# A change to a kernel

A Trainium2 kernel in Tile for eight cores. Each change is traced through the code before it is run; then its result is given, and at the end why.

## The inputs

From the reference program:

~~~python
D_MODEL = 2048
BATCH = 1
SEQ = 256
DEPTH = 1
GRID_W = 64
CTX_LEN = 256
MLA_HEADS = 8
Q_LORA = 512
KV_LORA = 256
NOPE_DIM = 128
ROPE_DIM = 64
V_DIM = 128
QK_DIM = NOPE_DIM + ROPE_DIM
ROPE_THETA = 10000.0
Q_BLOCK = 128
CHUNK = 128
SGU_GROUPS = 8
SGU_WIDTH = 1024
SGU_GROUP_DIM = SGU_WIDTH // SGU_GROUPS
D_FF = ((8 * D_MODEL // 3 + 255) // 256) * 256
N_BRANCH = 2
N_MOD = 6
EPS = 1e-6
OFF_KVC = Q_LORA
OFF_U = OFF_KVC + KV_LORA + ROPE_DIM
OFF_V = OFF_U + SGU_WIDTH
OFF_GATE = OFF_V + SGU_WIDTH
IN_COLS = OFF_GATE + N_BRANCH * D_MODEL
kernel_name = "hybrid_mla_sgu_prefix_dit_block"
_first_inputs = setup_float32
_narrow_inputs = setup_float32
~~~

The reference program's inputs, by name, type and shape, before any split over the cores:

~~~text
x: bfloat16 [1, 256, 2048]
c: bfloat16 [1, 2048]
ctx: bfloat16 [1, 256, 2048]
c_ctx: bfloat16 [2048]
w_mod: bfloat16 [1, 2048, 12288]
b_mod: bfloat16 [1, 12288]
norm1_g: bfloat16 [1, 2048]
w_in: bfloat16 [1, 2048, 6976]
q_norm_g: bfloat16 [1, 512]
kv_norm_g: bfloat16 [1, 256]
w_uq: bfloat16 [1, 512, 1536]
w_ukv: bfloat16 [1, 256, 2048]
qk_norm_q: bfloat16 [1, 192]
qk_norm_k: bfloat16 [1, 192]
sgu_norm_g: bfloat16 [1, 1024]
sgu_norm_b: bfloat16 [1, 1024]
w_spatial: bfloat16 [1, 8, 128, 128]
b_spatial: bfloat16 [1, 8, 128]
w_br_attn: bfloat16 [1, 1024, 2048]
w_br_sgu: bfloat16 [1, 1024, 2048]
w_out: bfloat16 [1, 2048, 2048]
norm2_g: bfloat16 [1, 2048]
w_ffn_in: bfloat16 [1, 2048, 11264]
w_ffn_out: bfloat16 [1, 5632, 2048]
~~~

## The kernel

This version passes the check below. Parts that the changes do not touch are left out, as marked.

~~~python
import contextlib
import ml_dtypes
import numpy as np
from concourse import bass, mybir
F32 = mybir.dt.float32
BF = mybir.dt.bfloat16
ALU = mybir.AluOpType
AF = mybir.ActivationFunctionType
AX = mybir.AxisListType
G8 = [list(range(8))]
EPS = 1e-6
WINDOW = 1100 * 1024
ALL = ("core_a", "core_b", "hbm")
def input_shard_spec():
    return {
        "x": (None, None, ALL),
        "ctx": (None, None, ALL),
        "w_uq": (None, None, ALL),
        "w_ukv": (None, None, ALL),
        "w_spatial": (None, ALL, None, None),
        "b_spatial": (None, ALL, None),
        "sgu_norm_g": (None, ALL),
        "sgu_norm_b": (None, ALL),
        "w_br_attn": (None, None, ALL),
        "w_br_sgu": (None, None, ALL),
        "w_out": (None, None, ALL),
        "norm1_g": (None, ALL),
        "norm2_g": (None, ALL),
        "w_ffn_out": (None, None, ALL),
    }
def _tables():
    freqs = 10000.0 ** (-np.arange(16) / 16.0)
    tab = np.zeros((2, 2, 2, 16, 64))
    for part, pos in ((0, np.arange(4)), (1, np.arange(64))):
        ang = freqs[:, None] * pos[None, :]
        tab[0, part, :, :, :len(pos)] = np.cos(ang)
        tab[1, part, 0, :, :len(pos)] = -np.sin(ang)
        tab[1, part, 1, :, :len(pos)] = np.sin(ang)
    return tab.reshape(128, 64).astype(np.float32), np.eye(128).astype(ml_dtypes.bfloat16)
def kernel(tc, ins, outs):
    nc = tc.nc
    out = outs[0]
    V, S, P, PE = nc.vector, nc.scalar, nc.gpsimd, nc.tensor
    rope_np, const_np = _tables()
    rope_d = nc.inline_tensor(rope_np, name="rope_tab")
    const_d = nc.inline_tensor(const_np, name="const_tab")
    with contextlib.ExitStack() as es:
        es.enter_context(tc.manual_schedule())
        pool = es.enter_context(tc.sbuf_pool(name="sb", bufs=1))
        wp = es.enter_context(tc.sbuf_pool(name="wt", bufs=1))
        tp = es.enter_context(tc.sbuf_pool(name="tp", bufs=8))
        pm = es.enter_context(tc.psum_pool(name="pm", bufs=5))
        ps = es.enter_context(tc.psum_pool(name="ps", bufs=3))
        def sb(name, shape, dt=BF):
            return pool.tile(shape, dt, name=name)
        def wt(name, shape, offset):
            return wp.tile(shape, BF, name=name, offset=offset)
        cnt = [0]
        def tmp(shape, dt=BF):
            cnt[0] += 1
            return tp.tile(shape, dt, name=f"tmp{cnt[0]}", tag="tmp")
        def mmt(shape, dt=F32):
            cnt[0] += 1
            return pm.tile(shape, dt, name=f"mm{cnt[0]}", tag="mm")
        def smt(shape, dt=F32):
            cnt[0] += 1
            return ps.tile(shape, dt, name=f"sm{cnt[0]}", tag="sm")
        loads = []
        def load(dst, src, nbytes=131072, after=None):
            ins = nc.sync.dma_start(out=dst, in_=src)
            total = nbytes
            dep = mybir.DependencyInfo(mybir.DependencyClass.Sync, mybir.DependencyReason.DATA)
            for name, n in reversed(loads):
                total += n
                if total > WINDOW:
                    tc.add_manual_dep(ins.ins, name, dep, reason="load window")
                    break
            if after is not None:
                tc.add_manual_dep(ins.ins, after.ins.name, dep, reason="behind the exchange")
            loads.append((ins.ins.name, nbytes))
            return ins
        warm_in = sb("warm_in", [128, 512])
        V.memset(warm_in[:], 0.0)
        def warm(n):
            pw_ = smt([128, 512])
            for _ in range(n):
                PE.matmul(pw_[:], lhsT=warm_in[:, 0:128], rhs=warm_in[:], start=True, stop=True)
        RA, RB, RC, RD = 0, 16384, 45056, 67584
        ss_all = sb("ss_all", [128, 8, 4], F32)
        lrecv = [sb(f"lrecv{e}", [128, 8, n]) for e, n in enumerate((160, 128))]
        lat_all = [sb(f"lat_all{e}", [128, 8, n]) for e, n in enumerate((160, 128))]
        hx_all = sb("hx_all", [128, 8, 512])
        vs_all = sb("vs_all", [128, 8, 4], F32)
        os_all = sb("os_all", [128, 2, 8, 256])
        oT_all, sT_all = os_all[:, 0], os_all[:, 1]
        m_all = sb("m_all", [128, 2, 8, 256])
        y_all = sb("y_all", [128, 2, 8, 264])
        y2_all = sb("y2_all", [128, 8, 1], F32)
        f_c0 = hx_all
        f_c1, f_t = [], []
        for n0, buf in ((1024, os_all), (2048, m_all)):
            flat = buf[:].rearrange("p a r f -> p (a r f)")
            f_c1.append((flat[:, 0:n0].rearrange("p (r f) -> p r f", r=8),
                         flat[:, n0:3072].rearrange("p (r f) -> p r f", r=8)))
            f_t.append(flat[:, 3072:3584].rearrange("p (i f) -> p i f", i=4))
        fin = y_all[:, :, :, 0:256]
        vecs = sb("vecs", [25, 128])
        P.memset(vecs[:], 0.0)
# ... lines 109 to 120 left out
        pid = nc.sync.partition_id()
        S.dma_start(out=xs[:], in_=ins["x"][0].rearrange("(t p) f -> p t f", p=128))
        S.dma_start(out=cs[:], in_=ins["ctx"][0].rearrange("(t p) f -> p t f", p=128))
        S.dma_start(out=cT[:, 0, :], in_=ins["c"][0].rearrange("(p j) -> p j", p=128))
        S.dma_start(out=cT[:, 1, :], in_=ins["c_ctx"].rearrange("(p j) -> p j", p=128))
        gqn = sb("gqn", [128, 4])
        P.dma_start(out=const[:, 0:128], in_=const_d[:, :])
        for r0, n, w, src in (
            (0, 2, 128, ins["norm1_g"][0].rearrange("(r n) -> r n", n=128)),
            (2, 2, 128, ins["norm2_g"][0].rearrange("(r n) -> r n", n=128)),
            (8, 2, 128, ins["kv_norm_g"][0].rearrange("(r n) -> r n", n=128)),
            (10, 1, 128, ins["qk_norm_q"][0:1, 0:128]),
            (11, 1, 128, ins["qk_norm_k"][0:1, 0:128]),
            (12, 1, 64, ins["qk_norm_q"][0:1, 128:192]),
        ):
            P.dma_start(out=vecs[r0:r0 + n, 0:w], in_=src)
        P.dma_start(out=gqn[:], in_=ins["q_norm_g"][0].rearrange("(p j) -> p j", p=128))
        wm1 = wt("wm1", [128, 16, 2, 256], RA)
        j0 = 0
        for nj in (4, 4, 4, 4):
            for i in range(2):
                load(wm1[:, j0:j0 + nj, i, :], wm_v[:, j0:j0 + nj, i, bass.ds(pid * 256, 256)], 65536 * nj)
            j0 += nj
            if j0 == 8:
                load(vecs[13:25, :],
                     ins["b_mod"][0].rearrange("(i n) -> i n", i=6)[:, bass.ds(pid * 256, 256)]
                     .rearrange("i (b n) -> i b n", n=128), 6144)
        wl = wt("wl", [128, 2, 832], RB + 24576)
        for j in range(2):
            load(wl[:, j, :], ins["w_in"][0, bass.ds(pid * 256 + 128 * j, 128), 0:832], 212992)
        win = wt("win", [128, 16, 768], RB)
        win_v = ins["w_in"][0].rearrange("(j p) n -> p j n", p=128)
        def load_win(c0, n, base, step, jn, after=None, qs=(0, 1, 2, 3)):
            for q in qs:
                load(win[:, q * jn:(q + 1) * jn, c0:c0 + n],
                     win_v[:, q * jn:(q + 1) * jn, bass.ds(pid * step + base, n)], 262144, after)
        wuq = sb("wuq", [128, 4, 192])
        wukv = sb("wukv", [128, 2, 256])
        load(wuq[:], ins["w_uq"][0].rearrange("(p j) n -> p j n", p=128), 196608)
        load(wukv[:], ins["w_ukv"][0].rearrange("(j p) n -> p j n", p=128))
        load_win(128, 128, 1856, 128, 4, None, (0,))
        wsp = sb("wsp", [128, 128])
        bsp = sb("bsp", [1, 128])
        bsg = sb("bsg", [1, 128])
        ones = sb("ones", [128, 128])
        V.memset(ones[:], 1.0)
        ones32 = sb("ones32", [128, 128], F32)
        V.memset(ones32[:], 1.0)
        mhalf = sb("mhalf", [128, 4], F32)
        V.memset(mhalf[:], -0.5)
        def rsqrt_small(dst, src, n):
            P.tensor_tensor(dst, src, mhalf[:, 0:n], op=ALU.pow)
        with tc.collective(
            replica_groups=G8, sems=26,
            shared_outs=[t[:] for t in (ss_all, *lrecv, *lat_all, hx_all, vs_all, os_all, m_all, y_all, y2_all)],
        ) as cc:
            sems = list(cc.sems)
            mark = sb("mark", [1, 1], F32)
            def allgather(dst, src, pattern="R p f -> S p R f", marked=False):
                sem = sems.pop(0)
                inc = cc.remote_dma_broadcast_einops(dst, src, remote_sem=sem, repeat=pattern)
                cc.wait_inc(sem, inc, acquire=[dst])
                if marked:
                    return P.memset(mark[:], 0.0)
            def alltoall(dst, src, marked=False):
                sem = sems.pop(0)
                inc = cc.remote_dma_broadcast_einops(dst, src, remote_sem=sem, rearrange="R p S f -> S p R f")
                cc.wait_inc(sem, inc, acquire=[dst])
                if marked:
                    return P.memset(mark[:], 0.0)
            ss = sb("ss", [128, 4], F32)
            for t in range(2):
                S.activation(tmp([128, 256])[:], xs[:, t, :], AF.Square, accum_out=ss[:, t:t + 1])
                S.activation(tmp([128, 256])[:], cs[:, t, :], AF.Square, accum_out=ss[:, 2 + t:3 + t])
            allgather(ss_all[:], ss[:])
            th = sb("th", [128, 2, 16], F32)
            S.activation(th[:], cT[:], AF.Tanh, scale=0.5)
# ... lines 198 to 201 left out
            for g in range(4):
                p = slice(32 * g, 32 * g + 32)
                if g % 2 == 0:
                    src = rtab[p, 0:4].rearrange("p (a o) -> p a o", o=1)
                else:
                    src = rtab[p, :].rearrange("p (o n) -> p o n", o=1)
                S.copy(rope[p, :].rearrange("p (a n) -> p a n", a=4), src.broadcast_to([32, 4, 64]))
            for g in range(2):
                p = slice(64 * g, 64 * g + 64)
# ... lines 211 to 241 left out
            def mod_part1(js, blocks=(0, 1)):
                for j in js:
                    for i in blocks:
                        for b in range(2):
                            PE.matmul(pmod[:, 2 * i + b, :], lhsT=wm1[:, j, i, 128 * b:128 * b + 128], rhs=sc[:, j, :],
                                      start=(j == 0 and i == 0 and b == 0), stop=(j == 15), skip_group_check=True)
# ... lines 248 to 277 left out
            def latent(e, s0, k, c0, eng):
                pl = mmt([128, 2, 256])
                for s in range(2):
                    for j in range(2):
                        cols = slice(512 + 128 * s, 640 + 128 * s) if e == 0 else slice(c0 + s, 512, 4)
                        PE.matmul(pl[:, s, :], lhsT=wl[:, j, cols], rhs=h[:, k, j, :],
                                  start=(s == 0 and j == 0), stop=(j == 1), skip_group_check=True)
                eng(part[e][:, :, s0:s0 + 2, :].rearrange("p S s i -> p s S i"),
                    pl[:].rearrange("p s (S i) -> p s S i", i=32))
            latent(0, 0, 0, 0, V.tensor_copy)
            latent(0, 2, 1, 0, S.copy)
            pl = mmt([128, 256])
            for k in range(2):
                for j in range(2):
                    PE.matmul(pl[64 * k:64 * k + 64, :], lhsT=wl[:, j, 768:832], rhs=h[:, k, j, :],
                              start=(j == 0), stop=(j == 1), skip_group_check=True)
            V.tensor_copy(part[0][:, :, 4, :], pl[:].rearrange("p (S i) -> p S i", i=32))
            alltoall(lrecv[0][:], part[0][:].rearrange("p S s i -> p S (s i)"))
            latent(1, 0, 0, 0, S.copy)
            latent(1, 2, 0, 2, V.tensor_copy)
            trig = alltoall(lrecv[1][:], part[1][:].rearrange("p S s i -> p S (s i)"), marked=True)
            load_win(128, 128, 1856, 128, 4, trig, (1, 2))
            S.activation(tmp([128, 1], F32)[:], mhalf[:, 0:1], AF.Gelu)
            xT = sb("xT", [128, 2, 256])
            pt = smt([128, 2, 256], BF)
            for j in range(2):
                for t in range(2):
                    PE.transpose(pt[:, j, 128 * t:128 * t + 128], xs[:, t, 128 * j:128 * j + 128], ident)
            V.tensor_copy(xT[:], pt[:])
            ident32 = sb("ident32", [128, 128], F32)
            V.tensor_copy(ident32[:], ident)
            gqk = sb("gqk", [128, 1], F32)
            V.tensor_tensor(gqk[:], vec[:, 10:11], vec[:, 11:12], op=ALU.mult)
            tq = sb("tq", [128, 256], F32)
            V.tensor_scalar_mul(tq[:], rope[:, 0:256], gq2[:, 0:1])
            pv2 = smt([128, 2], BF)
            PE.transpose(pv2[:], vecs2[:], ident[0:2, 0:2])
            vec2 = sb("vec2", [128, 2])
# ... lines 316 to 332 left out
                    V.tensor_copy(wr_out[:, :, b, hh, :], wr_in[:, :, b, 1 - hh, :])
            for j in range(2):
                V.tensor_scalar_mul(wkv[:, j, :], wukv[:, j, :], vec[:, 8 + j:9 + j])
            warm(1)
            lat = [sb(f"lat{e}", [128, n]) for e, n in enumerate((160, 128))]
            pls = mmt([128, 288])
            pvv = mmt([128, 2, 128])
            vg = sb("vg", [128, 2, 128], F32)
            vst = sb("vst", [128, 4], F32)
            def hchunk(k):
                return hx_all[:, k // 2, 256 * (k % 2):256 * (k % 2) + 256]
            def v_part(q):
                for t in range(2):
                    for k in range(4 * q, 4 * q + 4):
                        PE.matmul(pvv[:, t, :], lhsT=hchunk(k)[:, 128 * t:128 * t + 128], rhs=win[:, k, 128:256],
                                  start=(t == 0 and k == 0), stop=(k == 15), skip_group_check=True)
            trigs = []
            for e, c in ((0, slice(0, 160)), (1, slice(160, 288))):
                for r in range(8):
                    PE.matmul(pls[:, c], lhsT=ident, rhs=lrecv[e][:, r, :], start=(e == 0 and r == 0), stop=(r == 7),
                              skip_group_check=True)
                S.copy(lat[e][:], pls[:, c])
                trigs.append(allgather(lat_all[e][:], lat[e][:], marked=True))
                if e == 0:
                    load_win(128, 128, 1856, 128, 4, trigs[0], (3,))
                    v_part(0)
            trig = trigs[1]
            load_win(0, 128, 832, 128, 4, trig)
            load(wsp[:], ins["w_spatial"][0, 0], 65536)
            load(bsp[:], ins["b_spatial"][0], 1024)
            load(bsg[:], ins["sgu_norm_b"][0:1, :], 256)
            load_win(256, 256, 2880, 256, 4)
            load_win(512, 256, 4928, 256, 4)
            def slot(s, n=1):
                buf, s = (lat_all[0], s - 4) if s >= 4 else (lat_all[1], s)
                return buf[:, :, 32 * s:32 * (s + n)].rearrange("p R (s i) -> p s R i", i=32)
            kf = sb("kf", [128, 3, 128], F32)
            V.tensor_scalar_mul(kf[:, 0:2, :], rope[:].rearrange("p (t n) -> p t n", t=2), gk2[:, 0:1])
            V.tensor_scalar_mul(kf[:, 2, :], ones32[:], gk2[:, 0:1])
            wba = wt("wba", [128, 8, 256], RC + 14336)
            wbs = wt("wbs", [128, 8, 256], RC + 18432)
            wo = wt("wo", [128, 16, 256], RD)
            wm20 = wt("wm20", [128, 16, 2, 256], RA)
            blocks = {2: wm20[:, :, 0, :], 4: wm20[:, :, 1, :], 3: wt("wm23", [128, 16, 256], RC)[:],
                      5: sb("wm25", [128, 16, 256])[:]}
            last_mod = []
            def load_mod(i, after=None, qs=range(4)):
                for q in qs:
                    last_mod.append(load(blocks[i][:, 4 * q:4 * q + 4, :], wm_v[:, 4 * q:4 * q + 4, i, bass.ds(pid * 256, 256)],
                                         262144, after))
            def load_rows(w, nm, nj, qs=None, after=None):
                for q in qs or range(nj // 4):
                    load(w[:, 4 * q:4 * q + 4, :],
                         ins[nm][0].rearrange("(j p) n -> p j n", p=128)[:, 4 * q:4 * q + 4, :], 262144, after)
            load_mod(2)
            load_mod(4)
            load_rows(wba, "w_br_attn", 8)
            load_rows(wbs, "w_br_sgu", 8)
            load_rows(wo, "w_out", 16, range(1))
            gt = sb("gt", [128, 4, 256])
            def gate(b):
                pg = mmt([128, 256])
                for k in range(16):
                    PE.matmul(pg[:], lhsT=win[:, k, 256 + 128 * b:384 + 128 * b], rhs=hchunk(k),
                              start=(k == 0), stop=(k == 15))
                return lambda: S.activation(gt[:, b, :], pg[:], AF.Tanh, scale=0.5)
            def u_part():
                pu = smt([128, 256])
                for k in range(16):
                    PE.matmul(pu[:], lhsT=win[:, k, 0:128], rhs=hchunk(k), start=(k == 0), stop=(k == 15))
                return pu
            m2 = sb("m2", [128, 8], F32)
            def mod2(i, j0=0, j1=16, pm2=None):
                pm2 = pm2 or smt([128, 2])
                for j in range(j0, j1):
                    for b in range(2):
                        PE.matmul(pm2[:, b:b + 1], lhsT=blocks[i][:, j, 128 * b:128 * b + 128],
                                  rhs=sc[:, j, 0:1], start=(j == 0 and b == 0), stop=(j == 15), skip_group_check=True)
                if j1 == 16:
                    V.tensor_tensor(m2[:, 2 * i - 4:2 * i - 2], pm2[:], vec[:, 13 + 2 * i:15 + 2 * i], op=ALU.add)
                return pm2
            kvl = sb("kvl", [128, 4, 256])
            krl = sb("krl", [128, 256])
            skv = tmp([128, 5, 256])
            sqc = tmp([128, 4, 256])
            V.tensor_copy(kvl[:].rearrange("p s (R i) -> p s R i", i=32), slot(4, 4))
            V.tensor_copy(krl[:].rearrange("p (R i) -> p R i", i=32), slot(8)[:, 0])
            V.tensor_tensor(skv[:, 4, :], krl[:], krl[:], op=ALU.mult)
            V.tensor_tensor(skv[:, 0:4, :], kvl[:], kvl[:], op=ALU.mult)
            pqnr = mmt([128, 2, 256])
            pqn, pqr = pqnr[:, 0, :], pqnr[:, 1, :]
            v_part(1)
            pkv = [mmt([128, 2, 256]) for _ in range(2)]
            for t in range(4):
                for j in range(2):
                    PE.matmul(pkv[t // 2][:, t % 2, :], lhsT=kvl[:, 2 * (t // 2) + j, 128 * (t % 2):128 * (t % 2) + 128],
                              rhs=wkv[:, j, :], start=(t % 2 == 0 and j == 0), stop=(j == 1), skip_group_check=True)
            pst = smt([128, 2, 4])
            for t in range(4):
                c = slice(128 * (t % 2), 128 * (t % 2) + 128)
                PE.matmul(pst[:, 1, t:t + 1], lhsT=skv[:, 4, c], rhs=const[:, 384 + t // 2:385 + t // 2],
                          start=(t == 0), stop=True, skip_group_check=True)
                for j in range(2):
                    PE.matmul(pst[:, 0, t:t + 1], lhsT=skv[:, 2 * (t // 2) + j, c], rhs=ones[:, 0:1],
                              start=False, stop=(j == 1), skip_group_check=True)
            pkf = smt([128, 3, 128])
            for t in range(3):
                PE.transpose(pkf[:, t, :], kf[:, t, :], ident32[:])
            pkr = mmt([128, 4, 128])
            for t in range(4):
                g = t // 2
                PE.matmul(pkr[:, t, :], lhsT=krl[:, 128 * (t % 2):128 * (t % 2) + 128],
                          rhs=const[:, 128 + 128 * g:256 + 128 * g], start=(t == 0), stop=True, skip_group_check=True)
            v_part(2)
            v_part(3)
            for j in range(4):
                PE.matmul(pqn, lhsT=wq[:, j, 0:128], rhs=slot(j)[:, 0], start=(j == 0), stop=(j == 3),
                          skip_group_check=True)
            for j in range(4):
                PE.matmul(pqr, lhsT=wq[:, j, 128:256], rhs=slot(j)[:, 0], start=False, stop=(j == 3),
                          skip_group_check=True)
            s1 = sb("s1", [128, 4], F32)
            for t in range(4):
                S.activation(tmp([128, 128])[:], pkv[t // 2][:, t % 2, 0:128], AF.Square, accum_out=s1[:, t:t + 1])
            S.activation(sqc[:].rearrange("p s (R i) -> p s R i", i=32), slot(0, 4), AF.Square)
            for t in range(2):
                S.activation(vg[:, t, :], pvv[:, t, :], AF.Gelu, accum_out=vst[:, t:t + 1])
            for t in range(2):
                S.activation(tmp([128, 128])[:], vg[:, t, :], AF.Square, accum_out=vst[:, 2 + t:3 + t])
            sqn = tmp([128, 256])
            sqr = tmp([64, 256])
            S.activation(sqn[:], pqn, AF.Square)
            S.activation(sqr[:], pqnr[0:64, 1, :], AF.Square)
            tk = sb("tk", [128, 3, 2, 64], F32)
            V.tensor_copy(tk[:].rearrange("p t a d -> p t (a d)"), pkf[:])
            gkr = tk[:, 2, 0, :]
            d0 = sb("d0", [128, 4], F32)
            V.tensor_scalar(d0[:], pst[:, 0, :], 1.0 / 256, EPS, op0=ALU.mult, op1=ALU.add)
            rkv = sb("rkv", [128, 4], F32)
            rsqrt_small(rkv[:], d0[:], 4)
            i0 = sb("i0", [128, 4], F32)
            V.reciprocal(i0[:], d0[:])
            qn = sb("qn", [128, 256])
            qr = sb("qr", [128, 256])
            V.tensor_tensor(i0[:], i0[:], s1[:], op=ALU.mult)
            d1 = sb("d1", [128, 4], F32)
            V.tensor_tensor(d1[:], i0[:], pst[:, 1, :], op=ALU.add)
            V.tensor_scalar(d1[:], d1[:], 1.0 / 192, EPS, op0=ALU.mult, op1=ALU.add)
            rk = sb("rk", [128, 4], F32)
            rsqrt_small(rk[:], d1[:], 4)
            kr0 = tmp([128, 4, 64], F32)
            kr1 = tmp([128, 2, 64], F32)
            V.tensor_tensor(kr0[:, 0:2, :], pkr[:, 0:2, 0:64], tk[:, 0:2, 0, :], op=ALU.mult)
            V.tensor_tensor(kr1[:], pkr[:, 0:2, 64:128], tk[:, 0:2, 1, :], op=ALU.mult)
            for t in range(2):
                V.tensor_tensor(kr0[:, 2 + t, :], pkr[:, 2 + t, 0:64], gkr, op=ALU.mult)
            V.tensor_tensor(kr0[:, 0:2, :], kr0[:, 0:2, :], kr1[:], op=ALU.add)
            V.tensor_scalar_mul(qn[:], pqn, gqk[:, 0:1])
            V.tensor_tensor(qr[:], pqr, tq[:], op=ALU.mult)
            rkn = sb("rkn", [128, 4], F32)
            V.tensor_tensor(rkn[:], rk[:], rkv[:], op=ALU.mult)
            allgather(vs_all[:], vst[:])
            pu = u_part()
            pq = smt([128, 4])
            for t in range(2):
                c = slice(128 * t, 128 * t + 128)
                PE.matmul(pq[:, t:t + 1], lhsT=sqn[:, c], rhs=ones[:, 0:1], start=(t == 0), stop=False,
                          skip_group_check=True)
                PE.matmul(pq[:, t:t + 1], lhsT=sqr[:, c], rhs=ones[0:64, 0:1], start=False, stop=True,
                          skip_group_check=True)
                for j in range(4):
                    PE.matmul(pq[:, 2 + t:3 + t], lhsT=sqc[:, j, c], rhs=ones[:, 0:1], start=False, stop=(j == 3),
                              skip_group_check=True)
            knt = tmp([128, 4, 128])
            krt = tmp([128, 4, 128])
            vv = sb("vv", [128, 4, 128])
            for t in range(4):
                if t % 2 == 0:
                    V.tensor_scalar_mul(knt[:, t, :], pkv[t // 2][:, t % 2, 0:128], rkn[:, t:t + 1])
# ... lines 512 to 514 left out
                kd = krt[:, t, :].rearrange("p (a d) -> p a d", a=2)
                ks = kr0[:, t:t + 1, :].broadcast_to([128, 2, 64])
                if t % 2 == 0:
                    V.tensor_scalar_mul(kd, ks, rk[:, t:t + 1])
                else:
                    S.activation(kd, ks, AF.Copy, scale=rk[:, t:t + 1])
            ug = sb("ug", [128, 256], F32)
            S.activation(ug[:], pu[:], AF.Gelu)
            rq = sb("rq", [128, 2], F32)
            e2 = sb("e2", [128, 2], F32)
            V.tensor_scalar(e2[:], pq[:, 2:4], EPS / 512, EPS * EPS, op0=ALU.mult, op1=ALU.add)
            V.scalar_tensor_tensor(rq[:], pq[:, 0:2], 1.0 / 192, e2[:], op0=ALU.mult, op1=ALU.add)
            rsqrt_small(rq[:], rq[:], 2)
            for t in range(4):
# ... lines 529 to 531 left out
            warm(3)
            ptr = [smt([128, 4, 128], BF) for _ in range(2)]
            for src, dst in ((knt, ptr[0]), (krt, ptr[1])):
                for t in range(4):
                    PE.transpose(dst[:, t, :], src[:, t, :], ident)
            S.copy(kn[:].rearrange("p (t c) -> p t c", t=4), ptr[0][:])
            V.tensor_copy(kr[:].rearrange("p (t c) -> p t c", t=4), ptr[1][:])
            S.activation(tmp([128, 1], F32)[:], mhalf[:, 0:1], AF.Exp)
            V.tensor_scalar_mul(rq[:], rq[:], 192.0 ** -0.5)
            pT = sb("pT", [128, 4, 256])
            psc = []
            for t in range(2):
                c = slice(128 * t, 128 * t + 128)
                sc_ = mmt([128, 512])
                PE.matmul(sc_[:], lhsT=qn[:, c], rhs=kn[:], start=True, stop=False)
                PE.matmul(sc_[:], lhsT=qr[:, c], rhs=kr[:], start=False, stop=True)
                psc.append(sc_)
            pw = smt([128, 128], BF)
            PE.transpose(pw[:], wsp[:], ident)
            gate_done = [gate(0), gate(1)]
            mx = [sb(f"mx{t}", [128, 1], F32) for t in range(2)]
# ... lines 553 to 555 left out
            dg = [sb(f"dg{t}", [128, 128]) for t in range(2)]
            pr = [tmp([128, 512]) for t in range(2)]
            for t in range(2):
                V.reduce_max(mx[t][:], psc[t][:], axis=AX.X)
# ... lines 560 to 587 left out
            for t in range(2):
                p_ = mmt([128, 4, 128])
                for kb in range(4):
                    PE.matmul(p_[:, kb, :], lhsT=pr[t][:, 128 * kb:128 * kb + 128], rhs=dg[t][:], start=(kb == 0),
                              stop=True, skip_group_check=True)
                ppt.append(p_)
            S.copy(pT[:, :, 0:128], ppt[0][:])
            V.tensor_copy(pT[:, :, 128:256], ppt[1][:])
            pbs = smt([128, 128])
            PE.matmul(pbs[:], lhsT=bs32[:, 0, :], rhs=bs32[:, 1, :], start=True, stop=False)
            PE.matmul(pbs[:], lhsT=ones[0:1, :], rhs=bsp[0:1, :], start=False, stop=True)
            mod2(2)
            po = mmt([128, 256])
            for t in range(2):
                c = slice(128 * t, 128 * t + 128)
                for kb in range(4):
                    PE.matmul(po[:, c], lhsT=vv[:, kb, :], rhs=pT[:, kb, c], start=(t == 0 and kb == 0), stop=(kb == 3),
                              skip_group_check=True)
            oT = sb("oT", [128, 256])
            V.tensor_copy(oT[:], po[:])
            allgather(oT_all, oT[:])
            ugg = sb("ugg", [128, 256], F32)
            ugb = sb("ugb", [128, 2, 128], F32)
            V.tensor_scalar_mul(ugg[:], ug[:], gk2[:, 1:2])
            V.tensor_tensor(ugb[:], ug[:].rearrange("p (t n) -> p t n", t=2),
                            pbs[:].rearrange("p (o n) -> p o n", o=1).broadcast_to([128, 2, 128]), op=ALU.mult)
            for g in gate_done:
                g()
            pmx = mmt([128, 256])
            for t in range(2):
                c = slice(128 * t, 128 * t + 128)
                PE.matmul(pmx[:, c], lhsT=vn[:, t, :], rhs=wsT[:], start=(t == 0), stop=True, skip_group_check=True)
            sT = sb("sT", [128, 256])
            st32 = tmp([128, 256], F32)
            V.tensor_tensor(st32[:], pmx[:], ugg[:], op=ALU.mult)
            V.tensor_tensor(sT[:], st32[:], ugb[:].rearrange("p t n -> p (t n)"), op=ALU.add)
            trig = allgather(sT_all, sT[:], marked=True)
            load_rows(wo, "w_out", 16, range(1, 4), trig)
            load_mod(3, None, range(1))
            gate(2)()
# ... lines 628 to 632 left out
            for th in range(2):
# ... lines 634 to 651 left out
                else:
# ... lines 653 to 655 left out
                    wfo = wt("wfo", [128, 44, 256], RC)
                    def load_ffn(q0, q1, after):
                        for c0, n, jn, qs in ((0, 256, 4, q0), (256, 448, 2, q1)):
                            for q in qs:
                                for hf in range(2):
                                    load(wfi[:, jn * q:jn * q + jn, 704 * hf + c0:704 * hf + c0 + n],
                                         wfi_v[:, jn * q:jn * q + jn, bass.ds(pid * 704 + 5632 * hf + c0, n)],
                                         256 * n * jn, after)
# ... lines 664 to 670 left out
            def sumsq(sq):
                p2 = smt([128, 1])
                for b in range(2):
                    PE.matmul(p2[:], lhsT=sq[:, b, :], rhs=ones[:, 0:1], start=(b == 0), stop=(b == 1))
                return p2
# ... lines 676 to 706 left out
            def transpose_xn(t):
                px = smt([128, 256])
                for b in range(2):
                    PE.transpose(px[:, 128 * b:128 * b + 128], xn[:, b, 128 * t:128 * t + 128], ident32[:])
                S.copy(xnt[:, t, :], px[:])
# ... lines 712 to 715 left out
            def act_dst(j, th):
                if j < 2:
                    return act_c0[:, j, 128 * th:128 * th + 128]
                return act_c1[th][:, j - 2, :] if j < 5 else act_t[th][:]
            drs = [sb(f"dr{th}", [128, 128], F32) for th in range(2)]
            def norm2_stats(th):
                r2c = sb(f"r2c{th}", [128, 1], F32)
                src = y_all[:, 1, :, 130:132] if th == 0 else y2_all[:]
                V.reduce_sum(r2c[:], src, axis=AX.XY)
                V.tensor_scalar(r2c[:], r2c[:], 1.0 / 2048, EPS, op0=ALU.mult, op1=ALU.add)
                rsqrt_small(r2c[:], r2c[:], 1)
                V.tensor_scalar_mul(drs[th][:], ident32[:], r2c[:, 0:1])
            def norm2(th):
                pr2 = smt([128, 128])
                PE.matmul(pr2[:], lhsT=ones32[:], rhs=drs[th][:], start=True, stop=True)
                S.copy(r2[:, th, :], pr2[:])
            def w_a(j, k):
                return wfi[:, k, 128 * j:128 * j + 128]
            def w_b(j, k):
                return wfi[:, k, 704 + 128 * j:832 + 128 * j]
            def w_t(j, k):
                return w5[:, k, :]
            class Block:
                def __init__(self, cols, th):
                    self.cols, self.th, self.N, self.per = cols, th, 128 + th, 4 - th
                    self.banks = []
                    for g in range(0, len(cols), self.per):
                        self.banks.append(mmt([128, min(self.per, len(cols) - g), self.N]))
                def view(self, e):
                    return self.banks[e // self.per][:, e % self.per, :]
                def run(self, k0, k1):
                    for k in range(k0, k1):
                        rhs = y_all[:, self.th, k // 2, 132 * (k % 2):132 * (k % 2) + self.N]
                        for e, (w, j) in enumerate(self.cols):
                            PE.matmul(self.view(e), lhsT=w(j, k), rhs=rhs, start=(k == 0 and e % self.per == 0),
                                      stop=(k == 15), skip_group_check=True)
                def evict(self, sh):
                    self.sh, self.out, th = sh, [], self.th
                    for g, bank in enumerate(self.banks):
                        n = bank.shape[1]
                        if th == 1:
                            V.tensor_copy(sh[:, self.per * g:self.per * g + n], bank[:, :, 128])
                        o = tmp([128, n, 128], F32)
                        V.tensor_tensor(o[:], bank[:, :, 0:128], r2[:, th:th + 1, :].broadcast_to([128, n, 128]),
                                        op=ALU.mult)
                        self.out.append(o)
# ... lines 762 to 786 left out
            def s2():
                p2 = sumsq(sq2)
                t_ = sb("s21", [128, 1], F32)
                V.tensor_copy(t_[:], p2[:])
                return t_[:]
# ... lines 792 to 821 left out
            wo_v = ins["w_ffn_out"][0].rearrange("(R x) n -> x R n", R=8)
            def load_wfo(js, after=None):
                for j in js:
                    for g in range(2):
                        load(wfo[:, 8 * j + 4 * g:8 * j + 4 * g + 4, :], wo_v[128 * j:128 * j + 128, 4 * g:4 * g + 4, :],
                             262144, after)
# ... lines 828 to 848 left out
            tc.add_manual_dep(cc.last_trigger.ins, last_mod[-2].ins.name,
# ... lines 850 to 854 left out
            pf.update({(0, e): mmt([128, 128]) for e in range(2)})
            def ffn_out(t, tiles, rs_=None, es_=None):
                for j in tiles:
                    for r in rs_ or range(8 if j < 5 else 4):
# ... lines 859 to 888 left out
            def finish(t, c, acc, last):
                gg = tmp([128, 128], F32)
                V.tensor_tensor(gg[:], acc, g2r[:, c], op=ALU.mult)
                V.tensor_tensor(fo[:, t, c], gg[:], xnt[:, t, c], op=ALU.add)
                allgather(fin[:, t, :, c], fo[:, t, c])
                if last:
                    nc.sync.dma_start(out=out[0, 128 * t:128 * t + 128, :].rearrange("p (r f) -> p r f", r=8),
                                      in_=fin[:, t])
# ... lines 897 to 909 left out
~~~

## The check

Each version is built for the chip and then run in the instruction-level simulator with its race detector on. The run must end, and the outputs must be finite and agree with the reference within bounds. A version can fail by a data race, a semaphore race, a deadlock, NaN or inf, wrong values, a read of memory that it has not written, or a refusal by the build. The simulator fills memory that was never written with NaN and refuses most reads of bytes that still belong to an earlier tile. Tile gives a tile its slot at its first write; tiles of one tag take their slots in the order in which the code first writes them, while other ready work may be reordered; a deadlock over slots is found when the kernel is built.

## Change 1, to the kernel above

~~~diff
--- before.py
+++ after.py
@@ -2,6 +2,7 @@
 import ml_dtypes
 import numpy as np
 from concourse import bass, mybir
+from concourse.libnrt import ArmIdentity, PhysicalAddress, get_dma_mask_from_physical
 F32 = mybir.dt.float32
 BF = mybir.dt.bfloat16
 ALU = mybir.AluOpType
@@ -37,6 +38,8 @@
         tab[1, part, 0, :, :len(pos)] = -np.sin(ang)
         tab[1, part, 1, :, :len(pos)] = np.sin(ang)
     return tab.reshape(128, 64).astype(np.float32), np.eye(128).astype(ml_dtypes.bfloat16)
+def _core_of_rank():
+    return {ArmIdentity(k, n=128).logical: k for k in range(128)}
 def kernel(tc, ins, outs):
     nc = tc.nc
     out = outs[0]
@@ -53,8 +56,8 @@
         ps = es.enter_context(tc.psum_pool(name="ps", bufs=3))
         def sb(name, shape, dt=BF):
             return pool.tile(shape, dt, name=name)
-        def wt(name, shape, offset):
-            return wp.tile(shape, BF, name=name, offset=offset)
+        def wt(name, shape, offset, dt=BF):
+            return wp.tile(shape, dt, name=name, offset=offset)
         cnt = [0]
         def tmp(shape, dt=BF):
             cnt[0] += 1
@@ -90,6 +93,7 @@
         lrecv = [sb(f"lrecv{e}", [128, 8, n]) for e, n in enumerate((160, 128))]
         lat_all = [sb(f"lat_all{e}", [128, 8, n]) for e, n in enumerate((160, 128))]
         hx_all = sb("hx_all", [128, 8, 512])
+        uv_in = sb("uv_in", [128, 4, 128])
         vs_all = sb("vs_all", [128, 8, 4], F32)
         os_all = sb("os_all", [128, 2, 8, 256])
         oT_all, sT_all = os_all[:, 0], os_all[:, 1]
@@ -148,8 +152,14 @@
         wl = wt("wl", [128, 2, 832], RB + 24576)
         for j in range(2):
             load(wl[:, j, :], ins["w_in"][0, bass.ds(pid * 256 + 128 * j, 128), 0:832], 212992)
-        win = wt("win", [128, 16, 768], RB)
+        win = wt("win", [128, 16, 512], RB)
+        wuv = wt("wuv", [128, 2, 8, 256], RB + 16384)
         win_v = ins["w_in"][0].rearrange("(j p) n -> p j n", p=128)
+        odd = pid % 2
+        pair = pid - odd
+        def load_uv(e, q, after=None):
+            load(wuv[:, e, 4 * q:4 * q + 4, :],
+                 win_v[:, bass.ds(odd * 8 + 4 * q, 4), bass.ds(pair * 128 + (1856, 832)[e], 256)], 262144, after)
         def load_win(c0, n, base, step, jn, after=None, qs=(0, 1, 2, 3)):
             for q in qs:
                 load(win[:, q * jn:(q + 1) * jn, c0:c0 + n],
@@ -158,7 +168,7 @@
         wukv = sb("wukv", [128, 2, 256])
         load(wuq[:], ins["w_uq"][0].rearrange("(p j) n -> p j n", p=128), 196608)
         load(wukv[:], ins["w_ukv"][0].rearrange("(j p) n -> p j n", p=128))
-        load_win(128, 128, 1856, 128, 4, None, (0,))
+        load_uv(0, 0)
         wsp = sb("wsp", [128, 128])
         bsp = sb("bsp", [1, 128])
         bsg = sb("bsg", [1, 128])
@@ -171,8 +181,8 @@
         def rsqrt_small(dst, src, n):
             P.tensor_tensor(dst, src, mhalf[:, 0:n], op=ALU.pow)
         with tc.collective(
-            replica_groups=G8, sems=26,
-            shared_outs=[t[:] for t in (ss_all, *lrecv, *lat_all, hx_all, vs_all, os_all, m_all, y_all, y2_all)],
+            replica_groups=G8, sems=27,
+            shared_outs=[t[:] for t in (ss_all, *lrecv, *lat_all, hx_all, uv_in, vs_all, os_all, m_all, y_all, y2_all)],
         ) as cc:
             sems = list(cc.sems)
             mark = sb("mark", [1, 1], F32)
@@ -188,6 +198,17 @@
                 cc.wait_inc(sem, inc, acquire=[dst])
                 if marked:
                     return P.memset(mark[:], 0.0)
+            phys_of = _core_of_rank()
+            def swap_in_pair(dst, src):
+                sem = sems.pop(0)
+                for arm in tc.SwitchCoreId([mybir.EngineType.Pool], n=128):
+                    rank = arm.logical % 8
+                    other = phys_of[arm.logical - rank + (rank ^ 1)]
+                    mask = get_dma_mask_from_physical(int(arm), other)
+                    pa = PhysicalAddress.from_phys(other, node_id=arm.node_id_4)
+                    assert pa.rid == arm.pa.rid
+                    cc.remote_dma(dst, src(rank % 2), remote_sem=sem, pid=pa.pnc, routing_id=pa.rid, dma_engine_mask=mask)
+                    cc.wait_inc(sem, get_dma_mask_from_physical(other, int(arm)).bit_count(), acquire=[dst])
             ss = sb("ss", [128, 4], F32)
             for t in range(2):
                 S.activation(tmp([128, 256])[:], xs[:, t, :], AF.Square, accum_out=ss[:, t:t + 1])
@@ -296,7 +317,8 @@
             latent(1, 0, 0, 0, S.copy)
             latent(1, 2, 0, 2, V.tensor_copy)
             trig = alltoall(lrecv[1][:], part[1][:].rearrange("p S s i -> p S (s i)"), marked=True)
-            load_win(128, 128, 1856, 128, 4, trig, (1, 2))
+            load_uv(0, 1, trig)
+            load_uv(1, 0, trig)
             S.activation(tmp([128, 1], F32)[:], mhalf[:, 0:1], AF.Gelu)
             xT = sb("xT", [128, 2, 256])
             pt = smt([128, 2, 256], BF)
@@ -336,16 +358,18 @@
             warm(1)
             lat = [sb(f"lat{e}", [128, n]) for e, n in enumerate((160, 128))]
             pls = mmt([128, 288])
-            pvv = mmt([128, 2, 128])
-            vg = sb("vg", [128, 2, 128], F32)
+            pvv = mmt([128, 2, 256])
+            vg = wt("vg", [128, 2, 128], RD + 6144, F32)
             vst = sb("vst", [128, 4], F32)
             def hchunk(k):
                 return hx_all[:, k // 2, 256 * (k % 2):256 * (k % 2) + 256]
+            odd_pe, odd_v = PE.partition_id() % 2, V.partition_id() % 2
+            hx_half = hx_all[:].rearrange("p r f -> p (r f)")
             def v_part(q):
-                for t in range(2):
-                    for k in range(4 * q, 4 * q + 4):
-                        PE.matmul(pvv[:, t, :], lhsT=hchunk(k)[:, 128 * t:128 * t + 128], rhs=win[:, k, 128:256],
-                                  start=(t == 0 and k == 0), stop=(k == 15), skip_group_check=True)
+                for k in range(4 * q, 4 * q + 4):
+                    for t in range(2):
+                        PE.matmul(pvv[:, t, :], lhsT=hx_half[:, bass.ds(odd_pe * 2048 + (256 * k + 128 * t), 128)],
+                                  rhs=wuv[:, 0, k, :], start=(t == 0 and k == 0), stop=(k == 7), skip_group_check=True)
             trigs = []
             for e, c in ((0, slice(0, 160)), (1, slice(160, 288))):
                 for r in range(8):
@@ -354,15 +378,14 @@
                 S.copy(lat[e][:], pls[:, c])
                 trigs.append(allgather(lat_all[e][:], lat[e][:], marked=True))
                 if e == 0:
-                    load_win(128, 128, 1856, 128, 4, trigs[0], (3,))
+                    load_uv(1, 1, trigs[0])
                     v_part(0)
             trig = trigs[1]
-            load_win(0, 128, 832, 128, 4, trig)
-            load(wsp[:], ins["w_spatial"][0, 0], 65536)
+            load(wsp[:], ins["w_spatial"][0, 0], 65536, trig)
             load(bsp[:], ins["b_spatial"][0], 1024)
             load(bsg[:], ins["sgu_norm_b"][0:1, :], 256)
-            load_win(256, 256, 2880, 256, 4)
-            load_win(512, 256, 4928, 256, 4)
+            load_win(0, 256, 2880, 256, 4)
+            load_win(256, 256, 4928, 256, 4)
             def slot(s, n=1):
                 buf, s = (lat_all[0], s - 4) if s >= 4 else (lat_all[1], s)
                 return buf[:, :, 32 * s:32 * (s + n)].rearrange("p R (s i) -> p s R i", i=32)
@@ -393,13 +416,16 @@
             def gate(b):
                 pg = mmt([128, 256])
                 for k in range(16):
-                    PE.matmul(pg[:], lhsT=win[:, k, 256 + 128 * b:384 + 128 * b], rhs=hchunk(k),
+                    PE.matmul(pg[:], lhsT=win[:, k, 128 * b:128 * b + 128], rhs=hchunk(k),
                               start=(k == 0), stop=(k == 15))
                 return lambda: S.activation(gt[:, b, :], pg[:], AF.Tanh, scale=0.5)
             def u_part():
-                pu = smt([128, 256])
-                for k in range(16):
-                    PE.matmul(pu[:], lhsT=win[:, k, 0:128], rhs=hchunk(k), start=(k == 0), stop=(k == 15))
+                pu = smt([128, 2, 256])
+                for k in range(8):
+                    for g in range(2):
+                        PE.matmul(pu[:, g, :], lhsT=wuv[:, 1, k, 128 * g:128 * g + 128],
+                                  rhs=hx_half[:, bass.ds(odd_pe * 2048 + 256 * k, 256)],
+                                  start=(g == 0 and k == 0), stop=(k == 7), skip_group_check=True)
                 return pu
             m2 = sb("m2", [128, 8], F32)
             def mod2(i, j0=0, j1=16, pm2=None):
@@ -419,9 +445,14 @@
             V.tensor_copy(krl[:].rearrange("p (R i) -> p R i", i=32), slot(8)[:, 0])
             V.tensor_tensor(skv[:, 4, :], krl[:], krl[:], op=ALU.mult)
             V.tensor_tensor(skv[:, 0:4, :], kvl[:], kvl[:], op=ALU.mult)
+            uv_out = wt("uv_out", [128, 2, 512], RD)
+            uv_own = wt("uv_own", [128, 512], RD + 2048, F32)
             pqnr = mmt([128, 2, 256])
             pqn, pqr = pqnr[:, 0, :], pqnr[:, 1, :]
             v_part(1)
+            pkf = smt([128, 3, 128])
+            for t in range(3):
+                PE.transpose(pkf[:, t, :], kf[:, t, :], ident32[:])
             pkv = [mmt([128, 2, 256]) for _ in range(2)]
             for t in range(4):
                 for j in range(2):
@@ -435,30 +466,26 @@
                 for j in range(2):
                     PE.matmul(pst[:, 0, t:t + 1], lhsT=skv[:, 2 * (t // 2) + j, c], rhs=ones[:, 0:1],
                               start=False, stop=(j == 1), skip_group_check=True)
-            pkf = smt([128, 3, 128])
-            for t in range(3):
-                PE.transpose(pkf[:, t, :], kf[:, t, :], ident32[:])
             pkr = mmt([128, 4, 128])
             for t in range(4):
                 g = t // 2
                 PE.matmul(pkr[:, t, :], lhsT=krl[:, 128 * (t % 2):128 * (t % 2) + 128],
                           rhs=const[:, 128 + 128 * g:256 + 128 * g], start=(t == 0), stop=True, skip_group_check=True)
-            v_part(2)
-            v_part(3)
+            pu = u_part()
             for j in range(4):
                 PE.matmul(pqn, lhsT=wq[:, j, 0:128], rhs=slot(j)[:, 0], start=(j == 0), stop=(j == 3),
                           skip_group_check=True)
             for j in range(4):
                 PE.matmul(pqr, lhsT=wq[:, j, 128:256], rhs=slot(j)[:, 0], start=False, stop=(j == 3),
                           skip_group_check=True)
+            S.copy(uv_out[:, :, 0:256].rearrange("p g (t n) -> p t g n", t=2),
+                   pvv[:].rearrange("p t (g n) -> p t g n", g=2))
+            V.tensor_copy(uv_own[:, 0:256].rearrange("p (t n) -> p t n", t=2), pvv[:, :, bass.ds(odd_v * 128, 128)])
             s1 = sb("s1", [128, 4], F32)
             for t in range(4):
                 S.activation(tmp([128, 128])[:], pkv[t // 2][:, t % 2, 0:128], AF.Square, accum_out=s1[:, t:t + 1])
             S.activation(sqc[:].rearrange("p s (R i) -> p s R i", i=32), slot(0, 4), AF.Square)
-            for t in range(2):
-                S.activation(vg[:, t, :], pvv[:, t, :], AF.Gelu, accum_out=vst[:, t:t + 1])
-            for t in range(2):
-                S.activation(tmp([128, 128])[:], vg[:, t, :], AF.Square, accum_out=vst[:, 2 + t:3 + t])
+            S.copy(uv_out[:, :, 256:512], pu[:])
             sqn = tmp([128, 256])
             sqr = tmp([64, 256])
             S.activation(sqn[:], pqn, AF.Square)
@@ -487,22 +514,10 @@
             for t in range(2):
                 V.tensor_tensor(kr0[:, 2 + t, :], pkr[:, 2 + t, 0:64], gkr, op=ALU.mult)
             V.tensor_tensor(kr0[:, 0:2, :], kr0[:, 0:2, :], kr1[:], op=ALU.add)
-            V.tensor_scalar_mul(qn[:], pqn, gqk[:, 0:1])
-            V.tensor_tensor(qr[:], pqr, tq[:], op=ALU.mult)
+            swap_in_pair(uv_in[:].rearrange("p a n -> p (a n)"), lambda b: uv_out[:, 1 - b, :])
+            V.tensor_copy(uv_own[:, 256:512], pu[:].rearrange("p g t -> p (g t)")[:, bass.ds(odd_v * 256, 256)])
             rkn = sb("rkn", [128, 4], F32)
             V.tensor_tensor(rkn[:], rk[:], rkv[:], op=ALU.mult)
-            allgather(vs_all[:], vst[:])
-            pu = u_part()
-            pq = smt([128, 4])
-            for t in range(2):
-                c = slice(128 * t, 128 * t + 128)
-                PE.matmul(pq[:, t:t + 1], lhsT=sqn[:, c], rhs=ones[:, 0:1], start=(t == 0), stop=False,
-                          skip_group_check=True)
-                PE.matmul(pq[:, t:t + 1], lhsT=sqr[:, c], rhs=ones[0:64, 0:1], start=False, stop=True,
-                          skip_group_check=True)
-                for j in range(4):
-                    PE.matmul(pq[:, 2 + t:3 + t], lhsT=sqc[:, j, c], rhs=ones[:, 0:1], start=False, stop=(j == 3),
-                              skip_group_check=True)
             knt = tmp([128, 4, 128])
             krt = tmp([128, 4, 128])
             vv = sb("vv", [128, 4, 128])
@@ -518,8 +533,18 @@
                     V.tensor_scalar_mul(kd, ks, rk[:, t:t + 1])
                 else:
                     S.activation(kd, ks, AF.Copy, scale=rk[:, t:t + 1])
-            ug = sb("ug", [128, 256], F32)
-            S.activation(ug[:], pu[:], AF.Gelu)
+            V.tensor_scalar_mul(qn[:], pqn, gqk[:, 0:1])
+            V.tensor_tensor(qr[:], pqr, tq[:], op=ALU.mult)
+            pq = smt([128, 4])
+            for t in range(2):
+                c = slice(128 * t, 128 * t + 128)
+                PE.matmul(pq[:, t:t + 1], lhsT=sqn[:, c], rhs=ones[:, 0:1], start=(t == 0), stop=False,
+                          skip_group_check=True)
+                PE.matmul(pq[:, t:t + 1], lhsT=sqr[:, c], rhs=ones[0:64, 0:1], start=False, stop=True,
+                          skip_group_check=True)
+                for j in range(4):
+                    PE.matmul(pq[:, 2 + t:3 + t], lhsT=sqc[:, j, c], rhs=ones[:, 0:1], start=False, stop=(j == 3),
+                              skip_group_check=True)
             rq = sb("rq", [128, 2], F32)
             e2 = sb("e2", [128, 2], F32)
             V.tensor_scalar(e2[:], pq[:, 2:4], EPS / 512, EPS * EPS, op0=ALU.mult, op1=ALU.add)
@@ -536,6 +561,15 @@
                     PE.transpose(dst[:, t, :], src[:, t, :], ident)
             S.copy(kn[:].rearrange("p (t c) -> p t c", t=4), ptr[0][:])
             V.tensor_copy(kr[:].rearrange("p (t c) -> p t c", t=4), ptr[1][:])
+            uv = wt("uv", [128, 512], RD + 4096, F32)
+            V.tensor_tensor(uv[:], uv_own[:], uv_in[:].rearrange("p a n -> p (a n)"), op=ALU.add)
+            for t in range(2):
+                S.activation(vg[:, t, :], uv[:, 128 * t:128 * t + 128], AF.Gelu, accum_out=vst[:, t:t + 1])
+            for t in range(2):
+                S.activation(tmp([128, 128])[:], vg[:, t, :], AF.Square, accum_out=vst[:, 2 + t:3 + t])
+            allgather(vs_all[:], vst[:])
+            ug = sb("ug", [128, 256], F32)
+            S.activation(ug[:], uv[:, 256:512], AF.Gelu)
             S.activation(tmp([128, 1], F32)[:], mhalf[:, 0:1], AF.Exp)
             V.tensor_scalar_mul(rq[:], rq[:], 192.0 ** -0.5)
             pT = sb("pT", [128, 4, 256])
~~~

### Trace

1. The diff, hunk by hunk:
- Imports and `_core_of_rank`: a map from logical rank to physical core.
- `wt`: gains a dtype.
- `uv_in`: [128,4,128] BF, 1024 B per partition, added to the shared outputs. `sems` goes from 26 to 27.
- `win`: shrinks to [128,16,512]. New `wuv` [128,2,8,256] at RB+16384, filled by `load_uv`.
- `swap_in_pair`: one semaphore and a `remote_dma` on Pool.
- `pvv`: [128,2,256]. `vg` moves from `sb` to `wt` at RD+6144, F32. `v_part` and `u_part` run 8 chunks with a register offset.
- Gate columns shift by 256.
- `uv_out` at RD, `uv_own` at RD+2048, later `uv` at RD+4096.
- `pkf` moves ahead of `pkv`; `u_part` moves up; `pq`, `qn`, `qr`, the GELUs and `allgather(vs_all...)` move down.

2. Bytes at RB. `win` takes 16·512·2 = 16384, so [16384, 32768). `wuv` takes 2·8·256·2 = 8192, so [32768, 40960). `wl` starts at 16384+24576 = 40960. The three are disjoint.

3. Do the weight rows match the activations? Even core: rows j = 0..7 and `hx_half` offsets 256k+128t, k = 0..7, from 0 to 1920. Odd core: rows 8..15 and offsets from 2048 to 3968, the last slice ending at 4096 = 8·512. `load_uv(0,0)` and `load_uv(0,1,trig)` write `wuv[:,0]` chunks 0–3 and 4–7 before `v_part(0)` and `v_part(1)` read them. `load_uv(1,0)` and `load_uv(1,1)` write all eight chunks of `wuv[:,1]` for u. Columns start at `pair*128` + 1856 or 832, width 256, which covers both cores of a pair. Rows and columns agree.

4. The gates: `load_win(0,256,2880,...)` and `load_win(256,256,4928,...)` fill columns 0..511, and `gate(b)` reads 128b..128b+127, so up to 511 for b = 3. The shift is complete.

5. Accumulation in `pvv`: 2·256·4 = 2048 B, exactly one bank. The first matmul is k=0, t=0 with start; k=0, t=1 has no start and finds clear bits, so it overwrites. Later k accumulate, and k=7 stops. `pu` uses g in the same way. The Trainium skill's PSUM page gives this idiom: `first_mm` only on the first matmul in a bank, with groups in disjoint columns. It holds here.

6. The exchange values. `uv_out[:, g, 0:256]` holds v for column half g as (t n), and `uv_out[:, g, 256:512]` holds u for half g. Rank parity b sends `uv_out[:, 1-b]`, the partner's half. `uv_own` takes v at `odd_v*128` and u at `odd_v*256` of the flat (g t) row. Both addends have the order v then u, 512 wide. `uv_in` is flattened to 512. The sums are the full K sums, so no wrong value arises here.

7. PSUM slots, tag sm (3 banks). Order in the changed stretch: `pkf`, `pst`, `pu`, `pq`, the `warm(3)` tile, `ptr` 0, `ptr` 1. `pq` takes the bank of `pkf`, freed by the `tk` copy; the warm tile takes `pst`'s, freed by `d0` and `d1`; `ptr[0]` takes `pu`'s, freed by `S.copy(uv_out[:, :, 256:512], pu[:])` and the `uv_own` copy. None of these reads needs a later sm tile. Tag mm: `pls`, `pvv`, `pqnr`, two `pkv` fill five; `pkr` takes `pls`'s bank after the `lat` copies. The score tiles take those of `pvv` and `pqnr`, whose readers (`uv_out`, `uv_own`, `sqn`, `sqr`, `qn`, `qr`) are written earlier. No PSUM cycle by itself, provided those readers can run.

8. Bytes at RD = 67584. `wo` is [128,16,256] BF, 16·256·2 = 8192, so [67584, 75776). `uv_out`: 2·512·2 = 2048, [67584, 69632). `uv_own`: 512·4 = 2048, [69632, 71680). `uv`: [71680, 73728). `vg`: 2·128·4 = 1024, [73728, 74752). All four lie wholly inside `wo`.

9. Which is written first? The question is whether `wo` starts only after the four are finished. Its first write is `load_rows(wo, "w_out", 16, range(1))`, beside the `load_mod(4)`, `wba` and `wbs` loads. No hunk touches that line, and the line offset between the hunks on either side is 23 at both ends, so nothing there changed. It stands before `gt`, hence before `S.copy(uv_out...)`, `V.tensor_copy(uv_own...)`, `V.tensor_tensor(uv[:]...)` and the GELU into `vg`. `vg` has an earlier `wt` call, but a slot comes at the first write, so that call reserves nothing. `wo` therefore owns the range first. The load itself carries no dependency on the exchange: no `after` is passed, only the window edge to an earlier load.

10. Can `wo` give the range back in time? Its accessors include `load_rows(wo, "w_out", 16, range(1, 4), trig)`, where `trig` is the marked `allgather(sT_all, sT[:])`. `sT` is built from `st32` and `ugb`; `st32` uses `ugg`, both use `ug`, and `ug` is the GELU of `uv[:, 256:512]`. `uv` adds `uv_own` and `uv_in`, the latter fed by `uv_out`. So a write to `wo` stands behind `uv`, and the matmuls that read `wo` stand behind that write. `wo` cannot be released before `uv` exists.

11. The reverse edge: `uv_out` needs [67584, 69632), exactly the bytes of `wo[:, 0:4, :]`. Its first write must wait for `wo`'s release. The cycle is: `uv_out` slot → release of `wo` → load of `wo` rows 4–15 → `trig` → `sT` → `ug` → `uv` → `uv_out`. `uv_own` and `uv` have the same cycle on their own bytes.

12. Could reordering escape? For that, `wo`'s first load would have to slip behind `vg`'s last reader. That load is written earlier, with nothing tying it to `vg`. The one edge to `trig` sits on the later rows 4–15, not on rows 0–3. So nothing printed puts it behind `vg`'s last reader, and of tiles that overlap, the first writes keep program order.

13. Remaining places. `sems=27` matches one additional pop by `swap_in_pair`, since the loop over arms shares one `sem`. The swap reads `uv_out` after both copies; `V.tensor_tensor(uv...)` reads `uv_in` after `wait_inc(..., acquire=[dst])`. The Trainium skill does not say how the per-core switch counts; no fault is visible.

14. Weighing: the arithmetic, PSUM banks and exchange layout close. The placement at RD does not: four temporaries sit inside a tile whose first write precedes theirs and whose later write depends on them. The forecast is a deadlock over slots, found when the kernel is built. A weaker alternative is that the overlap surfaces as a read of another tile's bytes.

Verdict before the run: it deadlocks (chance of passing: 8 in 100).

### Result

The version deadlocked.

~~~text
concourse.bass_interp.DeadlockException: Deadlock detected!
Tile uv_out_520 (needed by I-588, InstTensorCopy from kernel.py::481) is waiting for a slot of tag 'offset=67584 bytes=2048 bufs=1 align_bytes=32' of pool 'wt' (bufs=1); live tiles on the bytes of that tag's free slots: wo_493.
If tiles on the same bytes must be live at the same time, give one of them other bytes, for example with offset= or a larger ring window.
Core 0, ins I-589, InstTensorCopy from kernel.py::483 deadlocked waiting for instruction I-588, InstTensorCopy from kernel.py::481 to complete in instruction I-589
Core 0, ins I-592, InstActivation from kernel.py::486 deadlocked waiting for instruction I-588, InstTensorCopy from kernel.py::481 to start in instruction I-592
Core 0, ins I-594, InstActivation from kernel.py::486 deadlocked waiting for instruction I-592, InstActivation from kernel.py::486 to start in instruction I-594
Core 0, ins I-596, InstActivation from kernel.py::486 deadlocked waiting for instruction I-594, InstActivation from kernel.py::486 to start in instruction I-596
Core 0, ins I-599, InstActivation from kernel.py::487 deadlocked waiting for instruction I-598, InstActivation from kernel.py::486 to start in instruction I-599
Core 0, ins I-600, InstTensorCopy from kernel.py::488 deadlocked waiting for instruction I-599, InstActivation from kernel.py::487 to start in instruction I-600
Core 0, ins I-603, InstActivation from kernel.py::491 deadlocked waiting for instruction I-599, InstActivation from kernel.py::487 to start in instruction I-603
Core 0, ins I-603, InstActivation from kernel.py::491 deadlocked waiting for instruction I-600, InstTensorCopy from kernel.py::488 to start in instruction I-603
Core 0, ins I-604, InstActivation from kernel.py::492 deadlocked waiting for instruction I-603, In
~~~

## Trying a fix

Steps 9 to 11 found this. The message's `uv_out_520`, first written at line 481, wants 2048 bytes at 67584 = RD, held by live `wo_493`. The first rows of `wo` must be loaded after `uv_out`, `uv_own`, `uv` and `vg`, beside its rows 4 to 15 behind `trig`.

~~~diff
--- before.py
+++ after.py
@@ -412,5 +412,4 @@
             load_rows(wba, "w_br_attn", 8)
             load_rows(wbs, "w_br_sgu", 8)
-            load_rows(wo, "w_out", 16, range(1))
             gt = sb("gt", [128, 4, 256])
             def gate(b):
@@ -657,5 +656,5 @@
             V.tensor_tensor(sT[:], st32[:], ugb[:].rearrange("p t n -> p (t n)"), op=ALU.add)
             trig = allgather(sT_all, sT[:], marked=True)
-            load_rows(wo, "w_out", 16, range(1, 4), trig)
+            load_rows(wo, "w_out", 16, range(4), trig)
             load_mod(3, None, range(1))
             gate(2)()
~~~

The first write of `wo` now follows those of all four temporaries, and `sT` already needs their results, so the cycle is gone; all 16 row blocks are still loaded and no bytes are added. The load window counts shift, harmlessly. The risks are a left-out reader of `wo` or `vg` on the wrong side of the new load, and a fault in the per-core swap that the deadlock hid. Chance of passing: 79 in 100.

The patched version passed the check.

The pass confirms that the slot cycle is gone and that the swap holds in the simulator; the patched version was not run on a chip. The patch cures the fault for the check, but "behind `trig`" is more than a repair must supply: the first load needs only to be written after the four temporaries. Its `trig` edge also holds rows 0 to 3 behind the Pool `memset` that follows the `sT` send, which breaking the cycle does not require. That `sT` needs `vg` rests on left-out lines.

## Why change 1 failed

The rule comes from the check's text and from how Tile places by offset: of tiles that overlap, the first writes keep program order, each waiting for the last use of the tiles written earlier on its bytes. Before the change `wo` was loaded at the same early point, but no other tile with a printed offset was given bytes in its range, so nothing that its later load depended on had to wait for it.

On a chip. The build stops while the instructions are being ordered, so no program exists and nothing reaches a chip.

The trace in hindsight. Steps 9 to 11 decided it and hold: `wo` is written first, its later load hangs on `trig`, and `uv_out` takes the bytes of `wo[:, 0:4, :]`. Step 12 tested the escape by reordering, and the message confirms that it stays closed, since `wo` is the live tile. The hedge in step 14, a read of another tile's bytes, did not occur. Step 7 misordered the mm tiles: it took `pqnr` at its `mmt` call, but its first write stands after those of both `pkv` tiles and `pkr`. So `pkr` is the fifth of them and `pqnr` takes the bank after `pls`; of the score tiles' banks, only `pvv`'s is as the step says. The reported cycle does not rest on this. Step 13 left the count of the per-core switch unproved; the patched version's pass in the simulator found no fault there.

To carry over. When new tiles are placed by offset on bytes of another tile, find that tile's first write in code order and all its later uses. If the first write precedes those of the new tiles and any later load or read of it waits on a result computed from them, the slots form a cycle.
